# A change to a kernel

A Trainium2 kernel in Tile. Each change is traced through the code before it is run; then its result is given, and at the end why.

## The inputs

From the reference program:

~~~python
D_MODEL = 1024
BATCH = 1
SEQ = 512
DEPTH = 2
F_WIDTH = D_MODEL
F_GROUP_DIM = 128
F_GROUPS = F_WIDTH // F_GROUP_DIM
RET_HEADS = 4
RET_DK = D_MODEL // RET_HEADS
RET_DV = D_MODEL // RET_HEADS
RET_QK = RET_HEADS * RET_DK
RET_V = RET_HEADS * RET_DV
CHUNK = 128
ROPE_BASE = 10000.0
DECAY_OFFSET_FWD = 0.0
DECAY_OFFSET_BWD = 0.5
D_FF = 2816
CONV_WIDTH = 3
N_MOD = 6
EPS = 1e-6
IN_SIZES = (F_WIDTH, RET_QK, RET_QK, RET_V, RET_V, D_MODEL, D_MODEL)
D_IN = F_WIDTH + 2 * RET_QK + 2 * RET_V + 2 * D_MODEL
DEPTH_2 = 1
CTX_LEN = 256
GRID_W = 64
N_MOD_2 = 9
M_HEADS = 4
M_HD = 128
M_W = M_HEADS * M_HD
CONV_W = 3
POOL_WINDOWS = (2, 4, 8, 16)
POOL_GROUPS = len(POOL_WINDOWS)
POOL_W = 512
POOL_GW = POOL_W // POOL_GROUPS
MIX_W = M_W + POOL_W
M_COLS = 3 * M_W + 4 * M_HEADS
IN_COLS = M_COLS + POOL_W
_drawn_inputs = setup_inputs
def setup_inputs(seed=0):
    out = dict(first_inputs(seed))
    for name, value in second_inputs(seed + 1).items():
        if name != "x":
            out[name + "_2"] = value
    return out
def setup_inputs(seed=0):
    import zlib
    import numpy as np
    out = dict(_drawn_inputs(seed))
    spreads = {}
    factors = {'norm1_g': 6.387,
     'norm2_g': 5.009,
     'conv_b': 5.343,
     'conv_b_2': 3.691,
     'i_bias_2': 8.0,
     'head_norm_2': 4.978}
    for name, (base, spread) in spreads.items():
        noise = np.random.default_rng([zlib.crc32(name.encode()), seed]).standard_normal(out[name].shape)
        drawn = base * np.exp(spread * noise) if base else spread * noise
        out[name] = __import__('jax').numpy.asarray(drawn.astype(out[name].dtype))
    for name, factor in factors.items():
        out[name] = (out[name] * factor).astype(out[name].dtype)
    return out
~~~

## The kernel

This version passes the check below. Parts that the changes do not touch are left out, as marked.

~~~python
import math
from contextlib import ExitStack
import numpy as np
import concourse.bass as bass
import concourse.tile as tile
from concourse import mybir
from concourse._compat import with_exitstack
from concourse.masks import make_identity
F32 = mybir.dt.float32
F32R = mybir.dt.float32r
BF16 = mybir.dt.bfloat16
I32 = mybir.dt.int32
AF = mybir.ActivationFunctionType
ALU = mybir.AluOpType
PSUM = bass.MemoryType.PSUM
P = 128
D = 1024
KD = D // P
S = 512
DEPTH = 2
DFF = 2816
NPAIR = DFF // P
HEADS = 4
CTX = 256
T2 = CTX + S
EPS = 1e-6
# ... lines 27 to 29 left out
HALVES = [(0, 256), (256, 512)]
RGUESS = 1596981248.0
RA, RB, RC, RD = -3.957985960161154, 4.58417016965793, -0.8428823065236795, 1.486394837158597
LEAD = 0.3741598747514828
WMAX = 1056
COLS = [
# ... lines 36 to 40 left out
COFF = {}
# ... lines 42 to 45 left out
NCOLS = _o
@with_exitstack
def tile_two_blocks(ctx: ExitStack, tc: tile.TileContext, I, out):
    nc = tc.nc
    pe, act, dve, pool_e, sp = nc.tensor, nc.scalar, nc.vector, nc.gpsimd, nc.sync
    cst = ctx.enter_context(tc.tile_pool(name="cst", bufs=1))
    xp = ctx.enter_context(tc.tile_pool(name="xp", bufs=1))
    wp = ctx.enter_context(tc.tile_pool(name="wp", bufs=4))
    hp = ctx.enter_context(tc.tile_pool(name="hp", bufs=8))
    tp = ctx.enter_context(tc.tile_pool(name="tp", bufs=6))
    crs = ExitStack()
    crp = crs.enter_context(tc.tile_pool(name="crp", bufs=1, side="right"))
    pp = ctx.enter_context(tc.tile_pool(name="pp", bufs=6, space=PSUM))
    sp_ = ctx.enter_context(tc.tile_pool(name="spp", bufs=2, space=PSUM))
    dp = ctx.enter_context(tc.tile_pool(name="dp", bufs=1, space=bass.MemoryType.DRAM))
    uid = [0]
    def nm(s):
        uid[0] += 1
        return f"{s}_{uid[0]}"
    def T(n=S, tag="t", pool=None, dt=F32, p=P, bufs=None):
        t = (pool or tp).tile([p, n], dt, tag=tag, name=nm(tag), bufs=bufs)
        return t
    def PS(n=S, tag="mm"):
        pool = pp if tag == "mm" else sp_
        return pool.tile([P, 512], F32, tag=tag, name=nm(tag))[:, :n]
    def f(ap):
        return ap.bitcast(F32)
    ident = cst.tile([P, P], F32, name="ident")
    make_identity(nc, ident)
    identL = cst.tile([P, P], F32, name="identL")
    dve.tensor_scalar(identL, ident, LEAD, None, op0=ALU.mult)
    meanc = cst.tile([P, 3], F32, name="meanc")
# ... lines 78 to 80 left out
    zero = cst.tile([1, P], BF16, name="zero")
    dve.memset(zero, 0.0)
    def col(name, i):
        o = COFF[name] + i
        return cols[:, o:o + 1]
    bgq = []
    bgr = [0.0, 0.0]
    def wload(src, n, p=P, eng=None, per=1):
        raw = wp.tile([P, WMAX], F32, tag="raw", name=nm("raw"), bufs=4)
        sp.dma_start(raw[:p, :n] if per == 1 else raw[:p, :n].rearrange("p (m c) -> p m c", m=per), src)
        w = wsplit(raw[:p, :n], n, p, eng)
        bgr[0] += bgr[1]
        while bgr[0] >= 1.0:
            bgr[0] -= 1.0
            if bgq:
                bgq.pop(0)()
        return w
    def wsplit(raw, n, p=P, eng=None):
        hi = wp.tile([P, WMAX], F32R, tag="whi", name=nm("whi"))
        lo = wp.tile([P, WMAX], F32R, tag="wlo", name=nm("wlo"))
        act.activation(hi[:p, :n], raw, AF.Copy)
        (eng or dve).tensor_tensor(lo[:p, :n], raw, f(hi[:p, :n]), op=ALU.subtract)
        return hi[:p, :n], lo[:p, :n]
    def whold(src, n, slots):
        raw = wp.tile([P, WMAX], F32, tag="raw", name=nm("raw"), bufs=4)
        sp.dma_start(raw[:, :n], src)
        hi, lo = slots()
        act.activation(hi, raw[:, :n], AF.Copy)
        dve.tensor_tensor(lo, raw[:, :n], f(hi), op=ALU.subtract)
        return hi, lo
    def wk(w, k, width=P):
        return w[0][:, k * width:(k + 1) * width], w[1][:, k * width:(k + 1) * width]
    def split(src, hi, lo, eng=None):
        act.activation(hi, src, AF.Copy)
        (eng or dve).tensor_tensor(lo, src, f(hi), op=ALU.subtract)
    def mm(outs, ws, first=True, last=True, more=False):
        if more:
            first = False
        n = len(ws)
        for k, (wh, wl) in enumerate(ws):
            for ps, r in outs:
                pe.matmul(ps, lhsT=wh, rhs=r[k][0], start=first and k == 0, stop=False, skip_group_check=more)
                pe.matmul(ps, lhsT=wh, rhs=r[k][1], start=False, stop=False, skip_group_check=more)
            for ps, r in outs:
                pe.matmul(ps, lhsT=wl, rhs=r[k][0], start=False, stop=last and k == n - 1,
                          skip_group_check=more)
    def rsqrt_small(m, n, tag="sy"):
# ... lines 128 to 144 left out
    def mean_sq(parts, n):
        nt = n // P
        pm = PS(nt, "sm")
        pe.matmul(pm, lhsT=zero, rhs=zero[:, 0:nt], start=True, stop=False)
        for i, (sq, mc) in enumerate(parts):
            for t in range(nt):
                pe.matmul(pm[:, t:t + 1], lhsT=sq[:, t * P:(t + 1) * P], rhs=meanc[:, mc:mc + 1],
                          start=False, stop=i == len(parts) - 1 and t == nt - 1)
        return pm
    def bcast(y, n):
        pr = PS(n, "sm")
        for t in range(n // P):
            pe.matmul(pr[:, t * P:(t + 1) * P], lhsT=y[:, t:t + 1].to_broadcast([P, P]), rhs=identL,
                      start=True, stop=True)
        return pr
    def rstd_bcast(parts, n):
        return bcast(rsqrt_small(mean_sq(parts, n), n // P), n)
    def sumsq(tiles, n, scale=None, tail=2, na=1):
        both = T() if scale else T(S, "acc", bufs=1)
        parts = [both[:, i * n:(i + 1) * n] for i in range(na)]
        for k, t in enumerate(tiles):
# ... lines 166 to 181 left out
    def cut(tiles, c):
        return [t[:, c[0]:c[1]] for t in tiles]
    def hslots(n, tags=("hh", "hl"), pool=None):
        return [((pool or hp).tile([P, n], F32R, tag=tags[0], name=nm(tags[0]), bufs=8),
                 (pool or hp).tile([P, n], F32R, tag=tags[1], name=nm(tags[1]), bufs=8)) for _ in range(KD)]
    def scale_shift(tiles, R, G, SH, h, c):
        n = c[1] - c[0]
        for k, t in enumerate(tiles):
            hi, lo = h[k][0][:, c[0]:c[1]], h[k][1][:, c[0]:c[1]]
            tt = T()[:, :n]
            dve.scalar_tensor_tensor(tt, t, G(k), R, op0=ALU.mult, op1=ALU.mult)
            act.activation(hi, tt, AF.Identity, bias=SH(k))
            dve.scalar_tensor_tensor(lo, tt, SH(k), f(hi), op0=ALU.add, op1=ALU.subtract)
    def norm_part(tiles, c, G, SH, h, tail=1):
        xs = cut(tiles, c)
        R = rstd_bcast(sumsq(xs, c[1] - c[0], tail=tail), c[1] - c[0])
        scale_shift(xs, R, G, SH, h, c)
    def silu_row(src, pool):
        b = pool.tile([P, D], F32, tag="crow", name=nm("crow"))
        sg = wp.tile([P, WMAX], F32, tag="raw", name=nm("csig"), bufs=4)[:, :D]
        sp.dma_start(b, src.to_broadcast([P, D]))
        act.activation(sg, b, AF.Sigmoid)
        dve.tensor_tensor(b, b, sg, op=ALU.mult)
        return b
    def modcols(src, dsts, idx, raws=None):
        for n_, i in enumerate(idx):
            if raws:
                raw = raws[n_]
            else:
                raw = wp.tile([P, WMAX], F32, tag="raw", name=nm("ada"), bufs=4)
# ... lines 212 to 218 left out
    def drain_bg(rate):
        while bgq:
            bgq.pop(0)()
        bgr[1] = rate
    def mcols(r, c):
        return [(hi[:, c[0]:c[1]], lo[:, c[0]:c[1]]) for hi, lo in r]
    def mtiles(srcs, rhs, parts, ws=None, mid=None):
        ws = ws or [wload(s_, D) for s_ in srcs]
        pss = [PS() for _ in srcs]
        for c in parts:
            for w, ps in zip(ws, pss):
                mm([(ps[:, c[0]:c[1]], mcols(rhs, c))], [wk(w, k) for k in range(KD)])
                if mid and ps is pss[1]:
                    mid()
                    mid = None
        return pss
    def whole(hl, n):
        t = T()[:, :n]
        dve.tensor_tensor(t, f(hl[0]), f(hl[1]), op=ALU.add)
        return t
    def combos(B, slot, out_, ks, n, third=True):
        for k in ks:
            b11, b12 = whole(B[0][k], n), whole(B[1][k], n)
# ... lines 242 to 244 left out
            if third:
                dve.tensor_tensor(b12, b22, b12, op=ALU.subtract)
            t2 = T()[:, :n]
            dve.tensor_tensor(t2, b22, t1, op=ALU.subtract)
            b21 = whole(B[2][k], n)
            dve.tensor_tensor(b21, b21, t2, op=ALU.subtract)
            for i_, t in ((0, t1), (1, t2), (2, b12), (3, b21)):
                if third or i_ != 2:
                    out_[i_].append(slot())
                    split(t, *out_[i_][-1])
    def third(B, out_, n):
        for k in range(4):
            b12, b22 = whole(B[1][k], n), whole(B[3][k], n)
            dve.tensor_tensor(b22, b22, b12, op=ALU.subtract)
            out_[2].append(B[1][k])
            split(b22, *B[1][k])
    def quad_w(srcs):
        ra, rb = (wp.tile([P, WMAX], F32, tag="raw", name=nm("raw"), bufs=4)[:, :D] for _ in (0, 1))
# ... lines 263 to 266 left out
        A = wsplit(ra, D)
        dve.tensor_tensor(rb[:, 0:S], ra[:, 0:S], rb[:, 0:S], op=ALU.subtract)
        dve.tensor_tensor(ra[:, 0:S], w1, ra[:, 0:S], op=ALU.subtract)
        S12 = [wp.tile([P, WMAX], F32R, tag=t_, name=nm(t_)) for t_ in ("whi", "wlo")]
        for i, src in ((1, ra[:, 0:S]), (0, w1)):
            split(src, *(t_[:, i * S:(i + 1) * S] for t_ in S12))
        dve.tensor_tensor(ra[:, S:D], ra[:, S:D], ra[:, 0:S], op=ALU.subtract)
        S3A = wsplit(rb, D)
        S4 = wsplit(ra[:, S:D], S)
        return A, S12, S3A, S4
    def quad(w, B, tc_, n, mid=None):
        T1, T2, T3, T4 = tc_
        B11, _, B21, B22 = B
        A, S12, S3A, S4 = w
        def four(w, o_):
            return [wk(w, 4 * o_ + k) for k in range(4)]
        pa, pb, pc = PS(n), PS(n), PS(n)
        if 2 * n <= S:
            t, u2 = T(), T()[:, n:2 * n]
            s1, u3 = t[:, 0:n], t[:, n:2 * n]
        else:
            s1, u2, u3 = (T()[:, :n] for _ in range(3))
        mm([(pa, B11)], four(A, 0))
        act.activation(s1, pa, AF.Copy)
        mm([(pb, T2)], four(S12, 1))
        dve.tensor_tensor(u2, s1, pb, op=ALU.add)
        mm([(pc, T1)], four(S12, 0))
        mm([(pb, T3)], four(S3A, 0), more=True)
        dve.tensor_tensor(u3, s1, pb, op=ALU.add)
        dve.tensor_tensor(u3, u3, pc, op=ALU.add)
        mm([(pa, B21)], four(A, 1), more=True)
        mm([(pb, T4)], four(S3A, 1), more=True)
        if mid:
            mid()
        dve.tensor_tensor(s1, s1, pb, op=ALU.add)
        mm([(pc, B22)], four(S4, 0), more=True)
        dve.tensor_tensor(u2, u2, pc, op=ALU.add)
        return pa, u2, t if 2 * n <= S else s1, u3
    def head_ws(up, nh):
        return {(j, half): wload(up[half * NPAIR + j], D, eng=pool_e) for j in range(nh) for half in (0, 1)}
    def ffn(segs, up, down, groups, act_fn, sink, fp, bufs, heads, tails, hold=True,
            ws=None, start=None, before_tail=None, mid=None, defer=False, seven=None, ahead=2):
        order = []
        for j in range(NPAIR):
            order.append(("p", 0, j))
            for gi, (a, b) in enumerate(groups[:-1]):
                if min(b + ahead, NPAIR) - 1 == j:
                    order.append(("d", gi, 0))
        hid = {}
        nh, hparts = heads
        first = {}
        ws = ws or head_ws(up, nh)
        ws = {jh: [wk(w, k) for k in range(KD)] for jh, w in ws.items()}
        xs_ = ExitStack()
        xw = None
        for j, half in [(j, half) for j in range(nh) for half in (0, 1)]:
            if (j, half) not in ws:
                xw = xw or xs_.enter_context(tc.tile_pool(name=nm("dw"), bufs=1, side="right"))
                raw = wp.tile([P, WMAX], F32, tag="raw", name=nm("raw"), bufs=4)
                sp.dma_start(raw[:, :D], up[half * NPAIR + j])
                ws[j, half] = []
                for i in (0, 1):
                    hl = [xw.tile([P, S], F32R, name=nm("dw")) for _ in (0, 1)]
                    split(raw[:, i * S:(i + 1) * S], *hl, eng=pool_e)
                    ws[j, half] += [wk(hl, k) for k in range(4)]
        for si, c in hparts:
            for j in range(nh):
                for half in (0, 1):
                    if (j, half, si) not in first:
                        first[j, half, si] = PS(segs[si][0])
                    mm([(first[j, half, si][:, c[0]:c[1]], mcols(segs[si][1], c))],
                       ws[j, half])
                if mid:
                    mid()
# ... lines 341 to 345 left out
        def hid_slots(hl=None):
            hl = hl or [fp.tile([P, total], F32R, tag=t_, name=nm("dh"), bufs=bufs) for t_ in ("dh0", "dl0")]
            at = [sum(n for n, _ in segs[:si]) for si in range(len(segs))]
            return hl, [tuple(t[:, o:o + n] for t in hl) for o, (n, _) in zip(at, segs)]
        some = {}
        def down_w(m, a, b, eng=None):
            nb = (b - a) * P
            per = D // nb
            if per < 2:
                return wload(down[m][:, a * P:b * P], nb, eng=eng)
            if m % per == 0:
                some[a] = wload(down[m:m + per, :, a * P:b * P].rearrange("m p c -> p m c"), per * nb, eng=eng, per=per)
            o = m % per * nb
            return tuple(t[:, o:o + nb] for t in some[a])
        ready = {}
        def quad_prep(j):
            ready[j] = quad_w([up[j], up[NPAIR + j]])
        for at, (kind, gi, j) in enumerate(order):
            coming = None
            if seven and at + 1 < len(order) and order[at + 1][0] == "p" and order[at + 1][2] >= nh + 2:
                coming = lambda j=order[at + 1][2]: quad_prep(j)
            if kind == "p" and seven and nh <= j < nh + 2:
                seven["sums"](j - nh)
            if kind == "p" and seven and j == nh + 2 and "third" in seven:
# ... lines 370 to 401 left out
        held = []
        hs_ = ExitStack()
        if hold:
            tw = hs_.enter_context(tc.tile_pool(name=nm("tw"), bufs=8))
            held = [whold(down[m][:, a * P:b * P], nb,
                          lambda: [tw.tile([P, nb], F32R, tag=t_, name=nm(t_)) for t_ in ("twh", "twl")])
# ... lines 408 to 411 left out
        for ti, (si, c, after) in enumerate(tails):
            def tail_ws(m):
                return held[m] if hold else down_w(m, a, b, pool_e if si else dve)
            def tail_mm(m, w, ps, k0, k1):
                mm([(ps, mcols([hid[j][si] for j in range(a + k0, a + k1)], c))],
                   [wk(w, k) for k in range(k0, k1)], first=k0 == 0, last=k1 == b - a)
# ... lines 418 to 438 left out
    def x_tile(dt=F32):
        return xp.tile([P, KD * S], dt, tag="x", name=nm("xb"))
    def x_cols(t):
        return [t[:, k * S:(k + 1) * S] for k in range(KD)]
# ... lines 443 to 446 left out
    stp = sts.enter_context(tc.tile_pool(name="stp", bufs=6, side="right"))
    def ada_load(i):
        t = stp.tile([P, D], F32, tag="ada", name=nm("ada"))
        sp.dma_start(t, I["adaT"][0][i])
        return t
    ada = {i: ada_load(i) for i in (8, 0)}
    cols = cst.tile([P, NCOLS], F32, name="cols")
    sp.dma_start(cols, I["cols"])
    mods = []
    for l in range(DEPTH):
        raw = cst.tile([P, 48], F32, name=f"modr{l}")
        mod = cst.tile([P, 48], F32, name=f"mod{l}")
        g1 = cst.tile([P, 16], F32, name=f"gm{l}")
        mods.append((raw, mod, g1))
    def mod1(l, idx, raws=None):
        modcols(I["adaT"][l], [(crow, mods[l][0], 48)], idx, raws)
    def fin1(l, a, b):
        raw, mod, gm = mods[l]
        o = COFF["adab"] + l * 48
        dve.tensor_tensor(mod[:, a:b], raw[:, a:b], cols[:, o + a:o + b], op=ALU.add)
        for c0, gname, dst in ((8, "n1g", 0), (32, "n2g", 8)):
            if a <= c0 < b:
                go = COFF[gname] + l * 8
                dve.scalar_tensor_tensor(gm[:, dst:dst + 8], mod[:, c0:c0 + 8], 1.0,
                                         cols[:, go:go + 8], op0=ALU.add, op1=ALU.mult)
    def token_mix(l, h, after, before_tail, ws, mo, mp, mid=None):
        raw, mod, gm = mods[l]
        win = I["winT"][l]
        yr = []
        with tc.tile_pool(name=f"ret{l}", bufs=1) as rp:
            cosT = rp.tile([P, S], F32, name=nm("cosT"))
            sinT = rp.tile([P, S], F32, name=nm("sinT"))
            sp.dma_start(cosT, I["rope_c"])
            sp.dma_start(sinT, I["rope_s"])
            def qk_of(hd):
                srcs = [win[8 + 2 * hd], win[9 + 2 * hd], win[16 + 2 * hd], win[17 + 2 * hd]]
                if hd == 0 and l == 0:
                    return hq["qk0"]
                if hd == 0:
                    return mtiles(srcs, h, HALVES, ws, mid)
                return mtiles(srcs[:2], h, [(0, S)]) + mtiles(srcs[2:], h, [(0, S)])
            def yr_slot():
                return [mp.tile([P, S], F32R, tag=t_, name=nm(t_), bufs=8) for t_ in ("yrh", "yrl")]
            pend = []
            def rot(pss, nme):
                r = []
                for e in (0, 1):
                    m1, m2 = T(), T()
                    dve.tensor_tensor(m1, pss[0], cosT if e == 0 else sinT, op=ALU.mult)
                    dve.tensor_tensor(m2, pss[1], sinT if e == 0 else cosT, op=ALU.mult)
                    dve.tensor_tensor(m1, m1, m2, op=ALU.subtract if e == 0 else ALU.add)
                    hi = rp.tile([P, S], F32R, tag=f"{nme}h{e}", name=nm(nme))
                    lo = rp.tile([P, S], F32R, tag=f"{nme}l{e}", name=nm(nme))
                    split(m1, hi, lo)
                    r.append((hi, lo))
                return r
            def qk_rot(hd, qq=None):
                qk = qq + mtiles([win[16 + 2 * hd], win[17 + 2 * hd]], h, [(0, S)]) if qq else qk_of(hd)
                return rot(qk[:2], "q"), rot(qk[2:], "k")
            q, kk = qk_rot(0)
            for hd in range(HEADS):
                dm = rp.tile([P, 896], F32, tag="dm", name=nm("dm"))
# ... lines 509 to 511 left out
                for lt in range(4):
# ... lines 513 to 523 left out
                    hi = rp.tile([P, 256], F32R, tag="vh", name=nm("vh"), bufs=4)
                    lo = rp.tile([P, 256], F32R, tag="vl", name=nm("vl"), bufs=4)
# ... lines 526 to 531 left out
                def scores(lt):
                    ps = PS()
                    mm([(ps, q)], [(kk[e][0][:, lt * P:(lt + 1) * P], kk[e][1][:, lt * P:(lt + 1) * P])
                                   for e in (0, 1)])
                    t = T()
                    dve.tensor_tensor(t, ps, dm[:, 384 - P * lt:896 - P * lt], op=ALU.mult)
                    hi = rp.tile([P, S], F32R, tag="ph", name=nm("ph"), bufs=3)
                    lo = rp.tile([P, S], F32R, tag="pl", name=nm("pl"), bufs=3)
                    split(t, hi, lo)
                    return hi, lo
                def values(lt, pr):
                    for e in (0, 1):
                        mm([(py[e], [pr])], [(vt[lt][0][:, e * P:(e + 1) * P], vt[lt][1][:, e * P:(e + 1) * P])],
                           first=lt == 0, last=lt == 3)
                sg, prs = [], []
                for e in (0, 1):
# ... lines 548 to 554 left out
                    s_ = rp.tile([P, S], F32, tag=f"sg{e}", name=nm("sg"))
# ... lines 556 to 568 left out
                acc = rp.tile([P, S], F32, tag="acc", name=nm("acc"))
# ... lines 570 to 581 left out
                def norm_head(acc=acc, yg=yg):
                    R = rstd_bcast([(acc, 1)], S)
                    for e in (0, 1):
                        hi, lo = yr_slot()
                        dve.tensor_tensor(yg[e], yg[e], R, op=ALU.mult)
                        split(yg[e], hi, lo)
                        yr.append((hi, lo))
# ... lines 589 to 591 left out
        pq = mo.enter_context(tc.tile_pool(name=f"pq{l}", bufs=1))
        with tc.tile_pool(name=f"fou{l}", bufs=1) as fp:
            gt_ = fp.tile([P, 317], F32, name=nm("dftg"))
            sp.dma_start(gt_, I["dft_g"])
            tabs = []
            for n_ in ("dft_c", "dft_s"):
                raw = wp.tile([P, WMAX], F32, tag="raw", name=nm("raw"), bufs=4)
                sp.dma_start(raw[:, :516], I[n_])
                hi = fp.tile([P, 516], F32R, name=nm("tbh"))
                lo = fp.tile([P, 516], F32R, name=nm("tbl"))
                split(raw[:, :516], hi, lo)
                tabs.append((hi, lo))
            asp = [[fp.tile([P, 8, 2], F32R, name=nm("asp")) for _ in (0, 1)] for st in (0, 1)]
            first_s = fp.tile([P, 8, 2], F32, name=nm("firsts"))
            def seq(outs, src, tab):
                mm([(outs, [(tab[0][:, st * 258:(st + 1) * 258], tab[1][:, st * 258:(st + 1) * 258])
                            for st in (0, 1)])], src)
            def split_bias(ps, bias, p):
                hi = pq.tile([P, 258], F32R, name=nm("pqh"))
                lo = pq.tile([P, 258], F32R, name=nm("pql"))
                if bias is None:
                    split(ps, hi[:p], lo[:p])
                else:
                    act.activation(hi[:p], ps, AF.Identity, bias=bias)
                    dve.scalar_tensor_tensor(lo[:p], ps, bias, f(hi[:p]), op0=ALU.add, op1=ALU.subtract)
                return hi[:p], lo[:p]
            for half in (0, 1):
                uc = fp.tile([P, 4, 258], F32, tag="uc", name=nm("uc"))
                Ue, Uo = [], []
                for g in range(4):
# ... lines 622 to 625 left out
                    ue = fp.tile([P, 256], F32, tag="ue", name=nm("ue"), bufs=5)
                    uo = fp.tile([P, 256], F32, tag="uo", name=nm("uo"), bufs=5)
# ... lines 628 to 632 left out
                for st in (0, 1):
# ... lines 634 to 640 left out
                    for dst, c0 in ((Ac, 0), (As, 65)):
                        hi = fp.tile([P, 4, 63], F32R, tag="ah", name=nm("ah"), bufs=4)
                        lo = fp.tile([P, 4, 63], F32R, tag="al", name=nm("al"), bufs=4)
# ... lines 644 to 650 left out
                first = fp.tile([P, 2], F32, tag="first", name=nm("first"), bufs=2)
# ... lines 652 to 662 left out
            first = fp.tile([P, 2], F32, tag="first", name=nm("first"), bufs=2)
# ... lines 664 to 667 left out
        with tc.tile_pool(name=f"mrg{l}", bufs=1) as gp:
            mg = []
            for m in range(8):
                rw = wp.tile([P, WMAX], F32, tag="raw", name=nm("rwf"), bufs=4)
# ... lines 672 to 676 left out
                wfs = gp.tile([16, P], F32, tag="wfs", name=nm("wfs"), bufs=1)
                sp.dma_start(wfs, I["wfS"][l, m])
                wfsh = gp.tile([16, P], F32R, tag="wfsh", name=nm("wfsh"), bufs=1)
                wfsl = gp.tile([16, P], F32R, tag="wfsl", name=nm("wfsl"), bufs=1)
# ... lines 681 to 705 left out
                hi = gp.tile([P, S], F32R, name=nm("mgh"))
                lo = gp.tile([P, S], F32R, name=nm("mgl"))
                split(sa, hi, lo)
                mg.append((hi, lo))
            def out_part(m, w, k0, c):
                ps = PS(c[1] - c[0])
                mm([(ps, mcols(mg[k0:k0 + 4], c))], [wk(w, k) for k in range(4)])
                dve.scalar_tensor_tensor(x[m][:, c[0]:c[1]], ps, mod[:, 16 + m:17 + m],
                                         x[m][:, c[0]:c[1]], op0=ALU.mult, op1=ALU.add)
            for m in range(8):
                out_part(m, wload(I["woutT"][l, m][:, 0:512], 512), 0, (0, S))
            held = [whold(I["woutT"][l, m][:, 512:1024], 512,
                          lambda: [mp.tile([P, S], F32R, tag=t_, name=nm(t_), bufs=8) for t_ in ("yrh", "yrl")])
# ... lines 719 to 728 left out
    def conv(ps, wname, bname, wi, bi, n, taps):
        t = T()[:, :n]
        act.activation(t, ps, AF.Identity, bias=col(bname, bi), scale=col(wname, taps[1] + wi))
        dve.scalar_tensor_tensor(t[:, 1:n], ps[:, 0:n - 1], col(wname, taps[0] + wi), t[:, 1:n],
                                 op0=ALU.mult, op1=ALU.add)
        dve.scalar_tensor_tensor(t[:, 0:n - 1], ps[:, 1:n], col(wname, taps[2] + wi), t[:, 0:n - 1],
                                 op0=ALU.mult, op1=ALU.add)
        return t
    c2rows = []
    m2r = cst.tile([P, 2, 72], F32, name="m2r")
    m2 = cst.tile([P, 2, 72], F32, name="m2")
    G2 = cst.tile([P, 2, 24], F32, name="G2")
    Z2 = cst.tile([P, 2, 24], F32, name="Z2")
    def mod2(i):
        if not c2rows:
            c2rows.append(silu_row(I["c2"], crp))
        if i < 40 and len(c2rows) < 2:
            c2rows.append(silu_row(I["cc"], hq["pool"]))
        modcols(I["wmodT"], [(c2rows[0], m2r[:, 0, :], 72)] + ([(c2rows[1], m2r[:, 1, :], 40)] if i < 40 else []), [i])
    hq = {}
    def n1(l):
        raw, mod, gm = mods[l]
        hq["h"] = hslots(S)
        return lambda c: norm_part(x, c, lambda k: gm[:, k:k + 1], lambda k: mod[:, k:k + 1], hq["h"])
    def n2(l):
        raw, mod, gm = mods[l]
        hq["h"] = hslots(S)
        return lambda c: norm_part(x, c, lambda k: gm[:, 8 + k:9 + k], lambda k: mod[:, 24 + k:25 + k], hq["h"])
# ... lines 757 to 773 left out
    fgG = cst.tile([P, 8], F32, name="fgG")
# ... lines 775 to 795 left out
    def start0(mp):
        raw, mod, gm = mods[0]
# ... lines 798 to 805 left out
        R = rstd_bcast([(acc, 0)], S)
# ... lines 807 to 809 left out
        def first_w(m):
            w = wload(win[m], D, eng=pool_e if m % 2 else dve)
            wks.append([wk(w, k) for k in range(KD)])
        def held_w(m):
            rw = wp.tile([P, WMAX], F32, tag="raw", name=nm("raw"), bufs=4)
            sp.dma_start(rw[:, :D], win[m])
            ks = []
            for j in (0, 1):
                hi, lo = (mp.tile([P, S], F32R, tag=t_, name=nm(t_), bufs=8) for t_ in ("yrh", "yrl"))
                split(rw[:, j * S:(j + 1) * S], hi, lo)
                ks += [wk((hi, lo), k) for k in range(4)]
            wks.append(ks)
# ... lines 822 to 856 left out
    for l in range(DEPTH):
        raw, mod, gm = mods[l]
        mo = ExitStack()
        mp = mo.enter_context(tc.tile_pool(name=f"mix{l}", bufs=1))
# ... lines 861 to 875 left out
        def after_mix(c):
            if nxt[0] is None:
                nxt[0] = n2(l)
            nxt[0](c)
        nextw = {}
        def before_mix_tail():
            drain_bg(0.0)
            nextw["ffn"] = head_ws(I["upT"][l], 2)
        mid = token_mix(l, h, after_mix, before_mix_tail, hq.get("ws"), mo, mp, mid)
        h = hq["h"]
        def start_ffn():
            if l == 0:
                for i in range(48):
                    bgq.append(lambda i=i: mod1(1, [i]))
                bgq.append(lambda: fin1(1, 0, 48))
            else:
                for i in range(40):
                    bgq.append(lambda i=i: mod2(i))
            bgr[1] = 0.8 if l == 0 else 0.68
        def before_ffn_tail():
            drain_bg(0.0)
            if l == 0:
                hq["ws"] = [wload(I["winT"][1][m], D) for m in (8, 9, 16, 17)]
            else:
                hq["ws"] = head_ws(I["up2T"][0], 2)
        def geglu(pa, pb, j, n):
            taps = [l * 132 + i * 44 for i in range(3)]
            a = conv(pa, "convw", "convb", j, l * 44 + j, n, taps)
            b = conv(pb, "convw", "convb", 22 + j, l * 44 + 22 + j, n, taps)
            act.activation(a, a, AF.Gelu)
            dve.tensor_tensor(a, a, b, op=ALU.mult)
            return a
        def sink1(si, m, ps, c, first):
            dve.scalar_tensor_tensor(x[m][:, c[0]:c[1]], ps, mod[:, 40 + m:41 + m], x[m][:, c[0]:c[1]],
                                     op0=ALU.mult, op1=ALU.add)
        nx = [None]
        def after_ffn(c, l=l, nx=nx):
            if l == 0:
                if nx[0] is None:
                    nx[0] = n1(1)
                nx[0](c)
            else:
                between(c)
        hd_ = (3, [(0, c) for c in HALVES])
        with tc.tile_pool(name=f"ffn{l}", bufs=1) as fp:
# ... lines 921 to 924 left out
    def pre(tiles, c, w_, j, h):
        norm_part(tiles, c, lambda k: G2[:, w_, 8 * j + k:8 * j + k + 1],
                  lambda k: m2[:, w_, 24 * j + k:24 * j + k + 1], h)
    def post(tiles, zt, c, w_, j, tail=2, on_dve=()):
        n = c[1] - c[0]
        zs, xs = cut(zt, c), cut(tiles, c)
        R = rstd_bcast(sumsq(zs, n, tail=tail), n)
        for k in range(KD):
            dve.scalar_tensor_tensor(zs[k], zs[k], Z2[:, w_, 8 * j + k:8 * j + k + 1], R,
                                     op0=ALU.mult, op1=ALU.mult)
            (dve if k in on_dve else pool_e).tensor_tensor(xs[k], xs[k], zs[k], op=ALU.add)
    def swiglu(pa, pb, j, n):
        s_ = T()[:, :n]
        act.activation(s_, pa, AF.Sigmoid)
        dve.tensor_tensor(s_, s_, pa, op=ALU.mult)
        dve.tensor_tensor(s_, s_, pb, op=ALU.mult)
        return s_
    def swiglu_quad(pa, c12, c21, c22, hl):
        n = hl[0].shape[1] // 2
        one = 2 * n <= S
# ... lines 945 to 955 left out
    def sink2(zs):
        def go(si, m, ps, c, first):
            zz = zs[si][m][:, c[0]:c[1]]
            if first:
                act.activation(zz, ps, AF.Copy)
            else:
                dve.tensor_tensor(zz, zz, ps, op=ALU.add)
        return go
    CC = (0, CTX)
    crs.close()
    cps = ExitStack()
    cp = cps.enter_context(tc.tile_pool(name="ctxp", bufs=1, side="right"))
    xcs = ExitStack()
    xcp = xcs.enter_context(tc.tile_pool(name="xcp", bufs=1, side="right"))
    def xc_tile(dt=F32):
        return xcp.tile([P, KD * CTX], dt, tag="xc", name=nm("xcb"))
    def xc_load(t):
        for k in range(KD):
            sp.dma_start(t[:, k * CTX:(k + 1) * CTX], I["ctxT"][:, k * CTX:(k + 1) * CTX])
        return [t[:, k * CTX:(k + 1) * CTX] for k in range(KD)]
# ... lines 976 to 979 left out
    xd = dp.tile([P, KD * S], F32, name="xd")
    def mid2(rest=mid):
        rest()
        pre(xc, CC, 1, 0, hc)
        for k in range(KD):
            for i_ in (0, 1):
                act.activation(hr[k][i_][:, 0:S - N3], f(h[k][i_][:, N3:S]), AF.Copy)
        for xs, r1, n in later:
            R1 = bcast(r1, n)
            for k in range(KD):
                dve.scalar_tensor_tensor(xs[k], xs[k], col("fing", k), R1, op0=ALU.mult, op1=ALU.mult)
        for k in range(KD):
            sp.dma_start(xd[:, k * S:(k + 1) * S], x[k])
# ... lines 993 to 996 left out
    zcp = zcs.enter_context(tc.tile_pool(name="zcp", bufs=1, side="right"))
    z = [zcp.tile([P, S], F32, name=nm("z")) for k in range(KD)]
    zc = [zcp.tile([P, CTX], F32, name=nm("zc")) for k in range(KD)]
    with tc.tile_pool(name="ffa", bufs=1) as fp:
        def lat_end(c):
            if hn2[0] is None:
                hn2[0] = hslots(S)
            post(x, z, c, 0, 0)
            pre(x, c, 0, 1, hn2[0])
        def ctx_end(c):
            post(xc, zc, c, 1, 0)
        qs = ExitStack()
        qp = qs.enter_context(tc.tile_pool(name="qp", bufs=1, side="right"))
        tz = qp.tile([P, 9 * N3], F32R, name=nm("tc"))
        places = []
        def slot():
            if not places:
                for t, n in ((xc_tile(F32R), KD * CTX), (x_tile(F32R), KD * S), (tz, 9 * N3)):
                    places.extend(t[:, o:o + N3] for o in range(0, n - N3 + 1, N3))
            return places.pop(), places.pop()
        Ts = [[], [], [], []]
        B = [mcols(h[0:4], (0, N3)), hr[0:4], mcols(h[4:8], (0, N3)), hr[4:8]]
        def sums(i):
            combos(B, slot, Ts, (2 * i, 2 * i + 1), N3, third=False)
        def reload():
            x[:] = x_cols(x_tile())
            for k in range(KD):
                sp.dma_start(x[k], xd[:, k * S:(k + 1) * S])
            xc[:] = xc_load(xc_tile())
# ... lines 1026 to 1035 left out
    with tc.tile_pool(name="ml", bufs=1) as mp, tc.tile_pool(name="ml2", bufs=1) as mp2:
        rows = mp.tile([36, 2], F32, name="rowc")
        sp.dma_start(rows, I["rowc"])
        dmk = mp.tile([P, 2, P], F32, name="dmk")
        sp.dma_start(dmk, I["dmk2"])
        wq = mp.tile([P, 4, P], F32, name="wq")
        wkk = mp.tile([P, 4, P], F32, name="wkk")
        sp.dma_start(wq, I["wq"])
        sp.dma_start(wkk, I["wk"])
        va = [mp.tile([P, 4, 130], F32, name=f"va{t}") for t in range(6)]
        gt = mp.tile([P, 6, 2, 36], F32, name="gt")
# ... lines 1047 to 1049 left out
        aT = mp.tile([P, 6, 36], F32, name="aT")
        eT = mp.tile([P, 4, 36], F32, name="eT")
        Mh = mp.tile([36, S], F32R, name="Mh")
        Ml = mp.tile([36, S], F32R, name="Ml")
        idr = mp.tile([36, 36], F32R, name="idr")
        act.activation(idr, ident[:36, :36], AF.Copy)
        so = [mp2.tile([P, S], F32, name=nm("so")) for _ in range(4)]
        us = [mp2.tile([P, T2], F32, name=nm("us")) for _ in range(4)]
        mixp = [None] * 8
        def mix_slot(m):
            mixp[m] = (hp.tile([P, S], F32R, tag="hh", name=nm("mxh"), bufs=8),
                       hp.tile([P, S], F32R, tag="hl", name=nm("mxl"), bufs=8))
            return mixp[m]
        def lhs(t, k):
            if t < 2:
                return tuple(a[:, t * P:(t + 1) * P] for a in hc[k])
            return tuple(a[:, (t - 2) * P:(t - 1) * P] for a in h[k])
        def values2(t, half, wv):
            ps = PS(264)
            for k in range(KD):
# ... lines 1070 to 1083 left out
        def pool_out(g):
            ps = PS()
            pe.matmul(ps, lhsT=wpl[:, g, :], rhs=pools[g], start=True, stop=True)
            t = T()
            act.activation(t, ps, AF.Identity, scale=col("pscale", g))
            split(t, *mix_slot(4 + g))
# ... lines 1090 to 1096 left out
        for half in (1, 0):
# ... lines 1098 to 1100 left out
        gp = pls.enter_context(tc.tile_pool(name="poolp", bufs=1))
        wpl = gp.tile([P, 4, P], F32, name="wpl")
        sp.dma_start(wpl, I["wpool"])
        pools = []
        for g, win in enumerate((2, 4, 8, 16)):
# ... lines 1106 to 1108 left out
            u = gp.tile([P, S], F32, tag="pu", name=nm("pu"), bufs=4)
# ... lines 1110 to 1113 left out
            a = gp.tile([P, 8, 80], F32, tag="pa", name=nm("pa"))
            pool_e.memset(a, 0.0)
            pool_e.tensor_copy(a[:, :, lo:lo + 64], u.rearrange("p (r c) -> p r c", r=8))
            b = gp.tile([P, 24, 64], F32, tag="pb", name=nm("pb"))
# ... lines 1118 to 1145 left out
        act.activation(gc, gc, AF.Exp, scale=-1.0)
# ... lines 1147 to 1152 left out
        act.activation(gb, gb, AF.Exp, scale=-1.0)
        def natural(dst, src):
            dve.tensor_copy(dst[0:32], src[0:32])
            for a, b in segs:
                dve.tensor_copy(dst[32:36, a:b], src[32:36, a:b][:, ::-1])
        for o_, ps in zip(so, mtiles([I["win2T"][4 + m] for m in range(4)], h, [(0, S)])):
# ... lines 1159 to 1162 left out
        natural(ga, gb)
        def by_token(src, dst, t0, nt):
            pt = PS(36 * nt, "sm")
            for t in range(nt):
                pe.matmul(pt[:, t * 36:(t + 1) * 36], lhsT=src[:, (t0 + t) * P:(t0 + t + 1) * P],
                          rhs=ident[:36, :36], start=True, stop=True)
            dve.tensor_copy(dst.rearrange("p t r -> p (t r)"), pt)
# ... lines 1170 to 1185 left out
        zx = mp2.tile([P, S], F32, name="zx")
        with tc.tile_pool(name="hd", bufs=1) as gp:
            def ex_tiles(hd):
                if hd % 2:
                    return [gp.tile([P, S], F32, tag="ex", name=nm("ex"), bufs=12) for _ in range(12)]
                both = [wp.tile([P, WMAX], F32R, tag=t_, name=nm("exw")) for _ in range(3) for t_ in ("whi", "wlo")]
                return [f(b_[:, j * S:(j + 1) * S]) for b_ in both for j in (0, 1)]
            def head_in(hd):
                q = gp.tile([P, S], F32, tag="q", name=nm("q"), bufs=2)
                kt = gp.tile([P, T2], F32, tag="k", name=nm("k"), bufs=2)
# ... lines 1196 to 1217 left out
                for i in range(6):
                    for d in (0, 1):
# ... lines 1220 to 1225 left out
                        else:
                            j = i - 2
                            act.activation(e[:, j * P:(j + 1) * P], md[:, j * P:(j + 1) * P], AF.Exp,
                                           bias=bias, scale=-1.0)
                            a, b = ((j + 1) * P, S) if d == 0 else (0, j * P)
                            if b > a:
                                act.activation(e[:, a:b], pm[:, a:b], AF.Exp, bias=bias, scale=-1.0)
                        ex[d].append(e)
                    ps = PS()
                    pe.matmul(ps, lhsT=kt[:, i * P:(i + 1) * P], rhs=q, start=True, stop=True)
                    for d in (0, 1):
                        if i < 2:
# ... lines 1238 to 1244 left out
            def head_sum(hd, ex):
                hn = gp.tile([P, 4, P], F32, tag="hn", name=nm("hn"), bufs=2)
                ss = T(8, "ss", bufs=2)[:, 0:4]
                for t in range(4):
# ... lines 1249 to 1256 left out
                    pv = po.rearrange("p (d c) -> p d c", d=2)
                    act.activation(dn2, pv[:, :, 128], AF.Copy)
                    dve.scalar_tensor_tensor(dn, dn2, -1.0, dn2, op0=ALU.mult, op1=ALU.max)
                    dve.tensor_tensor(dn, dn, eT[:, t, hd::32], op=ALU.max)
# ... lines 1261 to 1272 left out
            def head_out(hd, hn):
                pt = PS()
                for t in range(4):
                    pe.matmul(pt[:, t * P:(t + 1) * P], lhsT=hn[:, t, :], rhs=identL, start=True, stop=True)
                t_ = T()
                dve.scalar_tensor_tensor(t_, pt, col("hnorm", hd), so[hd], op0=ALU.mult, op1=ALU.mult)
                split(t_, *mix_slot(hd))
            ex = head_in(0)
            for hd in range(HEADS):
                hn = head_sum(hd, ex)
                if hd + 1 < HEADS:
                    ex = head_in(hd + 1)
                    head_out(hd, hn)
            z = [t_[:, 0:S] for t_ in us] + so[0:3] + [zx]
            sk = sink2([z])
            def out_part(m, w, k0, c):
                ps = PS(c[1] - c[0])
                mm([(ps, mcols(mixp[k0:k0 + 4], c))], [wk(w, k) for k in range(4)])
                sk(0, m, ps, c, k0 == 4)
            for m in range(KD):
                out_part(m, wload(I["wout2T"][m][:, 512:1024], 512), 4, (0, S))
                if m == 2:
                    head_out(3, hn)
        with tc.tile_pool(name="wo", bufs=1) as gp:
            held = [whold(I["wout2T"][m][:, 0:512], 512,
                          lambda: [gp.tile([P, S], F32R, tag=t_, name=nm(t_), bufs=8) for t_ in ("woh", "wol")])
                    for m in range(KD)]
            headw = head_ws(I["up2T"][1], 2)
            hlast = [(hp.tile([P, S], F32R, tag="hh", name=nm("hh"), bufs=8),
                      hp.tile([P, S], F32R, tag="hl", name=nm("hl"), bufs=8)) for _ in range(4)] + mixp[0:4]
            def out_end(c):
                post(x, z, c, 0, 1)
                pre(x, c, 0, 2, hlast)
            for m in range(KD):
                out_part(m, held[m], 0, HALVES[0])
            for m in range(KD):
                if m == 4:
                    out_end(HALVES[0])
                out_part(m, held[m], 0, HALVES[1])
            out_end(HALVES[1])
    zp = ctx.enter_context(tc.tile_pool(name="zp", bufs=1))
    z = [zp.tile([P, S], F32, name=nm("z")) for k in range(KD)]
    def finish(c):
        post(x, z, c, 0, 2, on_dve=(1, 3, 5, 7) if c[0] else ())
        for k in range(KD):
            (sp if k % 2 else act).dma_start(out[:, k * S + c[0]:k * S + c[1]], x[k][:, c[0]:c[1]])
    with tc.tile_pool(name="ffb", bufs=1) as fp:
        qs = ExitStack()
        qps = []
        def slot2():
            if not qps:
                qps.append(qs.enter_context(tc.tile_pool(name="qq", bufs=1, side="right")))
            return [qps[0].tile([P, 256], F32R, name=nm("tc")) for _ in (0, 1)]
        Ts2 = [[], [], [], []]
        B2 = [mcols(hlast[4 * i:4 * i + 4], c) for i in (0, 1) for c in HALVES]
        ffn([(S, hlast)], I["up2T"][1], I["down2T"][1], GROUPS3, swiglu, sink2([z]), fp, 8,
            (3, [(0, c) for c in HALVES]), [(0, c, finish) for c in HALVES], ws=headw,
            seven={"sums": lambda i: combos(B2, slot2, Ts2, (2 * i, 2 * i + 1), 256), "B": B2, "T": Ts2, "n": 256,
                   "fn": swiglu_quad, "end": qs.close})
def _consts():
# ... lines 1333 to 1354 left out
    c["dmask"] = dm
    p_, t_ = np.arange(P)[:, None], np.arange(P)[None, :]
    c["dmk2"] = np.stack([np.where(p_ > t_, 1e30, 0.0), np.where(p_ < t_, 1e30, 0.0)], 1)
    rc = np.zeros((4, P, 8, 64))
    for g, win in enumerate((2, 4, 8, 16)):
        lo, hi = win // 2, win - 1 - win // 2
        def cnt(n):
            t = np.arange(n)
            return np.minimum(t + hi, n - 1) - np.maximum(t - lo, 0) + 1.0
# ... lines 1364 to 1366 left out
def _mt(w):
    K, M = w.shape
    return w.reshape(K // P, P, M // P, P).transpose(2, 1, 0, 3).reshape(M // P, P, K)
def _colp(v):
    return v.reshape(-1, P).T
# ... lines 1372 to 1418 left out
def kernel(**inputs):
# ... lines 1420 to 1424 left out
    for name, a in arrays.items():
        aps[name] = nc.dram_tensor(name, a.shape, mybir.dt.from_np(a.dtype), kind="ExternalInput").ap()
    out = nc.dram_tensor("out", (P, KD * S), F32, kind="ExternalOutput").ap()
# ... lines 1428 to 1433 left out
~~~

## The check

Each version is built for the chip and then run in the instruction-level simulator with its race detector on. The run must end, and the outputs must be finite and agree with the reference within bounds. A version can fail by a data race, a semaphore race, a deadlock, NaN or inf, wrong values, a read of memory that it has not written, or a refusal by the build. The simulator fills memory that was never written with NaN and refuses most reads of bytes that still belong to an earlier tile. Tile gives a tile its slot at its first write; tiles of one tag take their slots in the order in which the code first writes them, while other ready work may be reordered; a deadlock over slots is found when the kernel is built. The race detector takes semaphore waits and drains, with what follows from them, as order. Queue order serves between TensorE's matmuls and transposes, except in the row-tile case below; on another engine it does not order a compute instruction's write after an earlier compute instruction's read, whatever the distance. It also counts as data races, when nothing orders them, two engines on one PSUM bank and 32-partition quadrant, reads included; two matmuls from different row tiles of one tiling mode into one bank and quadrant; and two Pool instructions in which different Q7 cores both read or both write the same 16 partitions, the cores being counted from each operand's start partition. A wait on an engine's compute instruction covers its earlier compute instructions. Most reads of SBUF or PSUM bytes last written under another tensor's name are refused, padding included.

## Change 1, to the kernel above

~~~diff
--- before.py
+++ after.py
@@ -1285,13 +1285,20 @@
                     head_out(hd, hn)
             z = [t_[:, 0:S] for t_ in us] + so[0:3] + [zx]
             sk = sink2([z])
-            def out_part(m, w, k0, c):
+            def out_part(m, w, k0, c, w4=None):
                 ps = PS(c[1] - c[0])
-                mm([(ps, mcols(mixp[k0:k0 + 4], c))], [wk(w, k) for k in range(4)])
-                sk(0, m, ps, c, k0 == 4)
+                ks = list(range(k0, k0 + 4)) + ([4, 5, 6, 7] if w4 else [])
+                mm([(ps, mcols([mixp[k] for k in ks], c))],
+                   [wk(w, k) for k in range(4)] + ([wk(w4, k) for k in range(4)] if w4 else []))
+                sk(0, m, ps, c, k0 == 4 or w4 is not None)
+            wtwo = {}
+            def last_four(m):
+                if m % 2 == 0:
+                    wtwo[0] = wload(I["wout2T"][m:m + 2, :, 512:1024].rearrange("m p c -> p m c"), D, per=2)
+                return tuple(t_[:, m % 2 * S:m % 2 * S + S] for t_ in wtwo[0])
             for m in range(KD):
-                out_part(m, wload(I["wout2T"][m][:, 512:1024], 512), 4, (0, S))
-                if m == 2:
+                out_part(m, last_four(m), 4, HALVES[0])
+                if m == 3:
                     head_out(3, hn)
         with tc.tile_pool(name="wo", bufs=1) as gp:
             held = [whold(I["wout2T"][m][:, 0:512], 512,
@@ -1306,9 +1313,9 @@
             for m in range(KD):
                 out_part(m, held[m], 0, HALVES[0])
             for m in range(KD):
-                if m == 4:
+                if m == 2:
                     out_end(HALVES[0])
-                out_part(m, held[m], 0, HALVES[1])
+                out_part(m, held[m], 0, HALVES[1], last_four(m))
             out_end(HALVES[1])
     zp = ctx.enter_context(tc.tile_pool(name="zp", bufs=1))
     z = [zp.tile([P, S], F32, name=nm("z")) for k in range(KD)]
~~~

### Trace

1. Hunks, in diff order.
 - Hunk 1a: `out_part` gains `w4`. Its contraction can cover `mixp[k0:k0+4]` plus `mixp[4..7]`, in one PSUM tile of tag "mm". The `first` flag to `sk` becomes `k0 == 4 or w4 is not None`.
 - Hunk 1b: `wtwo` and `last_four(m)` are new. One `wload(..., D, per=2)` covers two output tiles and takes tags "raw", "whi" and "wlo" of `wp`.
 - Hunk 1c: the first loop computes only `HALVES[0]` of the last four. `head_out(3, hn)` moves from m == 2 to m == 3.
 - Hunk 2: `out_end(HALVES[0])` moves from m == 4 to m == 2. The second loop calls `out_part(m, held[m], 0, HALVES[1], last_four(m))`, so it loads the last-four weights again and reads `mixp[4..7]` there.

2. Shapes of `last_four`. The source `I["wout2T"][m:m + 2, :, 512:1024]` is [2, 128, 512], rearranged to p m c = [128, 2, 512]. In `wload`, n = D = 1024 and `raw[:p, :n].rearrange("p (m c) -> p m c", m=2)` is [128, 2, 512], so they agree. 1024 is within `WMAX` = 1056. `wload` returns (hi, lo), each [128, 1024]. The slice `m % 2 * S` gives 0:512 for even m and 512:1024 for odd m, and `wk(w, k)` for k 0..3 stays inside it. The same form of load appears in `down_w`. Legal.

3. `out_part` with `w4`: ks = [0,1,2,3,4,5,6,7]; `mcols` yields 8 pairs and the weight list has 4 + 4 = 8. In `mm`, `r[k]` runs over 0..7, with `start` at k = 0 and stop at k = 7. The PSUM tile is 256 columns of its own bank. The pairing of heads with weight columns 0:512 and pools with 512:1024 is kept. It closes on the counts.

4. Is z written before it is added to? Columns 0:256: the first loop has k0 = 4, so `sk` copies; the `held` loop has k0 = 0 and no `w4`, so it adds. Columns 256:512: the second loop has `w4` not None (a tuple), so it copies the complete sum. Each column is first written by a copy. `out_end(HALVES[0])` reads z and x in columns 0:256 only, complete for all m after the `held` loop over `HALVES[0]`. Placing it at m == 2 is arithmetically sound.

5. `head_out(3, hn)` at m == 3 still precedes every read of `mixp[3]`, since the first loop reads only `mixp[4:8]`. Closed by `mixp[k0:k0 + 4]` with k0 = 4.

6. Question: can `hlast[0..3]` get slots of "hh"/"hl"? Those tags have `bufs=8`. `mixp[0..7]` fills all eight, and `mixp[0:4]` stay alive as `hlast[4..7]`. The four new tiles therefore need the slots of `mixp[4..7]`. Before, the last reads of `mixp[4..7]` were in the first loop. Now they are in `out_part(7, held[7], 0, HALVES[1], last_four(7))`, after `out_end(HALVES[0])` in the code. The first write of `hlast[0]`, the `act.activation(hi, tt, AF.Identity, ...)` in `scale_shift`, must wait for that matmul. Alone this need not be a cycle: the matmuls for m = 2..7 do not read `hlast[0..3]`, and ready work may be scheduled ahead of the blocked write. Four "t" tiles of `scale_shift` remain held out of 6, and the out_part chain takes none, since `sk` works on z and PSUM. So this place only delays, provided the weights for m = 2..7 can be prepared. That condition leads to the next step.

7. Weight slots. `wp` is opened with `bufs=4`; `wsplit` takes "whi" and "wlo" with no override, so four slots each. Writers in code order:
 - first loop: `last_four` at m = 0, 2, 4, 6 makes four pairs, each released after its two `out_part` calls;
 - `held` uses `whold`, which takes "raw" from `wp` but "woh"/"wol" from the pool "wo", so no "whi";
 - `headw = head_ws(I["up2T"][1], 2)` calls `wload` for j in 0, 1 and half in 0, 1: four pairs, exactly all four slots of "whi" and of "wlo";
 - second loop: `last_four(0)` calls `wload` again, a fifth pair after the four of `headw`; then m = 2, 4, 6.

8. When is a `headw` slot released? Its readers are the matmuls in `ffn` on `hparts`, called with `ws=headw` and heads `(3, [(0, c) for c in HALVES])`. The loop `for si, c in hparts: for j in range(nh): for half in (0, 1)` reads `ws[j, half]` for `HALVES[0]` and again for `HALVES[1]`. So each pair's release waits at least for a matmul on `mcols(segs[0][1], HALVES[1])`, that is, `hlast` columns 256:512.

9. What writes those columns? `out_end(HALVES[1])`: `post(x, z, c, 0, 1)` takes `sumsq` over z columns 256:512 of all eight k, then `pre` writes `hlast`. z[0] columns 256:512 now come solely from `out_part(0, held[0], 0, HALVES[1], last_four(0))` via the copy in `sk`. That matmul reads the hi/lo made by `last_four(0)` in the second loop.

10. The chain closes: the write `act.activation(hi[:p, :n], raw, AF.Copy)` for the second-loop `last_four(0)` needs a "whi" slot; all four belong to `headw`; the first release needs ffn matmuls on `hlast` 256:512; those need `out_end(HALVES[1])`; that needs z[0] 256:512; that needs the blocked write.

11. Could reordering escape it, by writing the second-loop pair before `headw`? Tiles of one tag are first written in code order, and `headw` is written before the second loop in code, so its four come first on every schedule. Could `headw`'s slots not be full? Neither `ffn` nor anything printed between releases them early; `wk` only slices views. In the unchanged code the second loop took no "whi" tile, since `held[m]` lived in "wo", so `headw` could wait in all four slots. The omitted parts of `ffn` lie after the `hparts` reads and cannot remove those readers.

12. Other places. The "raw" tag has 4 buffers; `headw`'s raws are released after their split, so the DMA of `last_four(0)` can start, and only the split blocks. The "mm" PSUM tag has 6 slots, one per `out_part`; no further cycle arises from it. Step 6 meets the same stop: m = 7 never runs, so `hlast[0]` never gets its slot either.

13. Weighing. Shapes, flags and sums are right (steps 2 to 5). The fault is certain on every schedule: a slot cycle on "whi"/"wlo" between `headw` and the second-loop `last_four`. A deadlock over slots is found when the kernel is built, before any value is computed, so no race or wrong value can be met first. The forecast is a deadlock found at the build.

Verdict before the run: it deadlocks (chance of passing: 3 in 100).

### Result

The version deadlocked.

~~~text
DeadlockException: Deadlock detected!
Tile whi_4485_23427 (needed by I-23429, InstActivation from kernel.py::101) is waiting for a slot of tag 'whi' of pool 'wp' (bufs=4); all of that tag's slots are held by whi_4457_23283, whi_4460_23289, whi_4463_23295, whi_4466_23301.
Tile raw_4585_23943 (needed by I-23944, InstDMACopy from kernel.py::326) is waiting for a slot of tag 'raw' of pool 'wp' (bufs=4); all of that tag's slots are held by raw_4484_23425, raw_4525_23616, raw_4530_23674, raw_4535_23732.
Tile mm_4538_23738 (needed by I-23739, InstMatmult from kernel.py::122) is waiting for a slot of tag 'mm' of pool 'pp' (bufs=6); all of that tag's slots are held by mm_4487_23431, mm_4488_23457, mm_4528_23622, mm_4529_23648, mm_4533_23680, mm_4534_23706.
Tile hh_4468_23305 (needed by I-23586, InstActivation from kernel.py::193) is waiting for a slot of tag 'hh' of pool 'hp' (bufs=8); all of that tag's slots are held by mxh_4156_22037, mxh_4170_22123, mxh_4184_22207, mxh_4197_22285, mxh_4281_22615, mxh_4329_22794, mxh_4383_22979, mxh_4420_23157.
If the tiles on a line above must be live at the same time, raise bufs= for their tag or give some of them another tag.
  line 1435, in kernel: with tile.TileContext(nc) as tc:
~~~

## Trying a fix

Step 10 found this cycle: `whi_4485` is the second-loop `last_four(0)`, and `whi_4457`, `4460`, `4463`, `4466` are `headw`. The raw, mm and hh lines follow from it. The four `headw` pairs must be first written after the second loop's weights.

~~~diff
--- before.py
+++ after.py
@@ -1305,5 +1305,4 @@
                           lambda: [gp.tile([P, S], F32R, tag=t_, name=nm(t_), bufs=8) for t_ in ("woh", "wol")])
                     for m in range(KD)]
-            headw = head_ws(I["up2T"][1], 2)
             hlast = [(hp.tile([P, S], F32R, tag="hh", name=nm("hh"), bufs=8),
                       hp.tile([P, S], F32R, tag="hl", name=nm("hl"), bufs=8)) for _ in range(4)] + mixp[0:4]
@@ -1317,4 +1316,5 @@
                     out_end(HALVES[0])
                 out_part(m, held[m], 0, HALVES[1], last_four(m))
+            headw = head_ws(I["up2T"][1], 2)
             out_end(HALVES[1])
     zp = ctx.enter_context(tc.tile_pool(name="zp", bufs=1))
~~~

The four second-loop pairs now reuse slots that finished matmuls release, and `headw` follows them. The first four `hlast` tiles still wait for `mixp[4..7]`, but m = 2 to 7 reads none of them: the message shows mm tiles claimed past that blocked write. Four of six "t" tiles stay held, leaving two for k = 4 to 7, and the loop takes none. No space is added. The remaining risk is that delayed `hh` write or a fault hidden behind the build. Chance of passing: 88 in 100.

The patched version passed the check.

The patched version passed in the simulator and was not run on a chip. The run confirms that the cycle went with the place of `headw`, and that the wait for the "hh" slots does not block the build. The patch cures the fault and keeps all hunks of the change. It gives up preparing the `headw` weights ahead of the second loop. No printed place needs the same move.

## Why change 1 failed

The rule comes from the check's text: tiles of one tag get their slots in the code order of their first writes, and a closed wait over slots stops the build. A rotating tag must therefore not be filled by tiles whose readers depend on a tile of that tag written later. Before the change, the second loop used only `held[m]`, from pool "wo", and took no "whi" or "wlo", so `headw` could fill both tags safely.

On a chip. The build stops while the instructions are being ordered, so no program exists and nothing reaches a chip.

The trace in hindsight. Steps 7 to 10 decided it, and step 11 closed the way out by reordering. Step 12's view that "mm" adds no cycle of its own holds, since the patched version passes with `bufs=6` unchanged. Step 6's view that the "hh" wait alone only delays is borne out too: the patched version keeps the four new "hh"/"hl" pairs and `out_end(HALVES[0])` at m == 2, and it builds. Step 6's count of "t" tiles rests on the printed `scale_shift`; that `sumsq` leaves none held is likely, as part of it is left out.

To carry over. When a loop gains a load from a rotating tag, list the tiles of that tag written earlier in the code that still have a read to come: if they leave fewer of the `bufs` slots than the loop must hold at once, and each of them has a read that depends on that loop's result, the build deadlocks.
